# A change to a kernel

A Trainium2 kernel in raw Bass. Each change is traced through the code before it is run; then its result is given, and at the end why.

## The inputs

From the reference program:

~~~python
D_MODEL = 1024
BATCH = 1
SEQ = 1024
DEPTH = 1
DEC_BATCH = 1
DEC_SEQ = 64
PAST_LEN = 256
CHUNK = 64
N_META = 16
D_CONV = D_MODEL // 2
CONV_WIDTH = 3
RET_HEADS = 4
RET_HEAD_DIM = 128
D_RET = RET_HEADS * RET_HEAD_DIM
D_MIX = D_CONV + D_RET
D_FF = 4 * D_MODEL
ROPE_BASE = 10000.0
NORM_EPS = 1e-6
GN_EPS = 1e-5
D_IN = 3 * D_CONV + 4 * D_RET
IN_SPLITS = (D_CONV, 2 * D_CONV, 3 * D_CONV, 3 * D_CONV + D_RET, 3 * D_CONV + 2 * D_RET, 3 * D_CONV + 3 * D_RET)
kernel_name = "hymba_shortconv_retnet_stream_step"
_drawn_inputs = setup_inputs
def setup_inputs(seed: int = 0) -> dict:
    key = jax.random.key(seed)
    ks = jax.random.split(key, 14)
    f32 = jnp.float32
    return {
        "x_prompt": jax.random.normal(ks[0], (BATCH, SEQ, D_MODEL), f32),
        "x_sample": jax.random.normal(ks[1], (DEC_BATCH, DEC_SEQ, D_MODEL), f32),
        "state_conv": jax.random.normal(ks[2], (DEPTH, DEC_BATCH, CONV_WIDTH - 1, D_CONV), f32),
        "state_ret": 0.5 * jax.random.normal(ks[3], (DEPTH, DEC_BATCH, RET_HEADS, RET_HEAD_DIM, RET_HEAD_DIM), f32),
        "meta_tokens": jax.random.normal(ks[4], (N_META, D_MODEL), f32),
        "norm_mix_w": 1.0 + 0.02 * jax.random.normal(ks[5], (DEPTH, D_MODEL), f32),
        "w_in": jax.random.normal(ks[6], (DEPTH, D_MODEL, D_IN), f32) * D_MODEL ** -0.5,
        "conv_w": jax.random.normal(ks[7], (DEPTH, CONV_WIDTH, D_CONV), f32) * CONV_WIDTH ** -0.5,
        "ret_gn_w": 1.0 + 0.02 * jax.random.normal(ks[8], (DEPTH, D_RET), f32),
        "w_out": jax.random.normal(ks[9], (DEPTH, D_MIX, D_MODEL), f32) * D_MIX ** -0.5,
        "norm_ffn_w": 1.0 + 0.02 * jax.random.normal(ks[10], (DEPTH, D_MODEL), f32),
        "w_up": jax.random.normal(ks[11], (DEPTH, D_MODEL, D_FF), f32) * D_MODEL ** -0.5,
        "w_down": jax.random.normal(ks[12], (DEPTH, D_FF, D_MODEL), f32) * D_FF ** -0.5,
        "norm_final_w": 1.0 + 0.02 * jax.random.normal(ks[13], (D_MODEL,), f32),
    }
def setup_inputs(seed=0):
    import zlib
    import numpy as np
    out = dict(_drawn_inputs(seed))
    spreads = {}
    factors = {'ret_gn_w': 21.857, 'norm_ffn_w': 10.561, 'norm_final_w': 20.413, 'state_conv': 5.04}
    for name, (base, spread) in spreads.items():
        noise = np.random.default_rng([zlib.crc32(name.encode()), seed]).standard_normal(out[name].shape)
        drawn = base * np.exp(spread * noise) if base else spread * noise
        out[name] = __import__('jax').numpy.asarray(drawn.astype(out[name].dtype))
    for name, factor in factors.items():
        out[name] = (out[name] * factor).astype(out[name].dtype)
    return out
~~~

## The kernel

This version passes the check below. Parts that the changes do not touch are left out, as marked.

~~~python
from contextlib import ExitStack
import numpy as np
import concourse.bass as bass
from concourse import mybir
F32 = mybir.dt.float32
F32R = mybir.dt.float32r
ALU = mybir.AluOpType
ACT = mybir.ActivationFunctionType
P = 128
D = 1024
SEQ = 1024
SAMPLE = 64
PAST = 256
META = 16
DC = 512
HEADS = 4
HD = 128
# ... lines 18 to 21 left out
KT = D // P
TX = META + SEQ + SAMPLE
TH = (TX + 127) // 128 * 128
TY = SEQ + SAMPLE
TP = TY + SAMPLE
TILES = (TY + P - 1) // P
XTILES = (TX + P - 1) // P
META_AT = [META - 2, META - 1, *range(META - 2)]
SB = 384
# ... lines 31 to 34 left out
UNITS = [("k", 3 * DC + DC, TX), ("q", 3 * DC, TY), ("g", 3 * DC + 3 * DC, TY),
         ("xt", 0, TY + 2), ("c", 2 * DC, TY + 2), ("b", DC, TY)]
V_OFF = 3 * DC + 2 * DC
RUNS = len(UNITS) // 2
# ... lines 39 to 41 left out
IN_BANK = {"D0": D0_BANK, "D1": D1_BANK, "P1": C21_BANK, "P6": C21_BANK, "P7": C21_BANK, "P4": C21_BANK, "P2": C11_BANK,
           "P5": C12_BANK, "P3": C12_BANK}
IN_OPENS = ["P1", "P2", "P5"]
IN_TAPS = ["P1", "P6", "P5"]
# ... lines 46 to 60 stand in the diff
BY_DVE = [s for s in STEPS if s not in BY_ACT]
KORDER = [0, 1, 2, 4, 5, 6, 7, 3]
# ... lines 63 to 68 left out
OPS = 7
P1, P2, P6, P5, P7, P4, P3 = range(OPS)
# ... lines 71 to 78 left out
W_RAW = {"A11": (0, 0), "A12": (0, 1), "A21": (1, 0), "A22": (1, 1)}
# ... lines 80 to 86 left out
UP_OPERANDS = {"P1": ("A11", "B11"), "P2": ("A12", "B21"), "P6": ("S2", "T2"), "P5": ("S1", "T1"), "P7": ("S3", "T3"),
# ... lines 88 to 109 left out
FIN_PAIRS = [(6, 7), (0, 1), (2, 3), (4, 5)]
# ... lines 111 to 114 left out
    half = HD // 2
# ... lines 116 to 122 left out
    scale = HD ** -0.5
# ... lines 124 to 134 left out
def build(nc, x_prompt, x_sample, state_conv, state_ret, meta_tokens, norm_mix_w, w_in, conv_w, ret_gn_w,
# ... lines 136 to 138 left out
    with ctx:
        base = (nc.sbuf_base + 31) // 32 * 32
        place = {"at": base}
        def region(size):
            at = place["at"]
            place["at"] = at + (size + 31) // 32 * 32
            return at
        def sb(name, shape, at, dt=F32):
            return nc.alloc_sbuf_tensor_at(name, shape, dt, offset=at)
        xt_dram = nc.dram_tensor("xt_parts", [4, P, 4, SB], F32, kind="Internal").ap()
        tx_dram = nc.dram_tensor("tx_parts", [4, P, 4, SB], F32, kind="Internal").ap()
        r1 = region(36864 + 28672 + 2 * SLOTS * 2048)
        hn_hi = sb("hn_hi", [P, KT, TX], r1, F32R)
        hn_lo = sb("hn_lo", [P, KT, TX], r1 + 36864, F32R)
# ... lines 153 to 155 left out
        r_ih = r1 + 36864 + KT * TX * 4
        r_il = r_ih + 8 * 2048
        wo_hi = sb("wo_hi", [P, KT, D], r1, F32R)
        wo_lo = sb("wo_lo", [P, KT, D], r1 + 36864, F32R)
# ... lines 160 to 177 left out
        hw = sb("hw", [P, 2, D], r_fl)
        parts = [fo_hraw[:, 2, :], fo_hraw[:, 3, :], fo_hraw[:, 4, :], fo_raw[:, 4, :]]
        squares = sb("squares", [P, D], r_fh + 5 * 2048)
# ... lines 181 to 189 stand in the diff
        assert r_il + 6 * 2048 + 544 + 512 <= r_fl + SLOTS * 2048
        r2 = region(KT * (TP + TY) * 4)
        r_mid = r2 + KT * TP * 4
        xr = sb("xr", [P, 4, D], r_mid + HEADS * TY * 4)
# ... lines 194 to 199 stand in the diff
        mid = sb("mid", [P, KT, TY], r_mid)
        mid_hi = sb("mid_hi", [P, KT, TP], r2, F32R)
        mid_lo = sb("mid_lo", [P, KT, TY], r2 + KT * TP * 4, F32R)
        mid_lo_raw = sb("mid_lo_raw", [P, KT, TY], r2 + KT * TP * 4)
        place["at"] = r2 + KT * (TP + TY) * 4
        ident = sb("ident", [P, P], region(512))
        bn = sb("bn", [P, 4, 6], region(96))
        mv = sb("mv", [P, 2], region(8))
        gs = sb("gs", [P, 3, 4], region(48))
# ... lines 209 to 215 stand in the diff
        r_f1 = region(512)
        f1_parts = sb("f1_parts", [P, P], r_f1, F32R)
# ... lines 218 to 224 left out
        cos_t = sb("cos_t", [P, TX], region(TX * 4))
        sin_t = sb("sin_t", [P, TX], region(TX * 4))
        qT = sb("qT", [P, SEQ + P], region((SEQ + P) * 4))
        kT = sb("kT", [P, SEQ + P], region((SEQ + P) * 4))
# ... lines 229 to 231 left out
        v8 = sb("v8", [P, HEADS, HD], region(2048))
        r_kd = region(2048)
        kd = sb("kd", [P, 4, HD], r_kd)
        sm = sb("sm", [P, 4, P], r_kd)
        r_on = region(2048)
        on = sb("on", [P, 4, HD], r_on)
# ... lines 238 to 241 left out
        i_raw = {name: sb(f"i_raw_{name}", [P, 512], i_low[name]) for name in I_LO}
        i_lo = {name: sb(f"i_lo_{name}", [P, 512], i_low[name], F32R) for name in I_LO if name not in ("A11", "A12")}
# ... lines 244 to 251 stand in the diff
        pp = [ctx.enter_context(nc.psum_tensor(f"pp{n}", [P, 1024], F32)) for n in range(4)]
        ps = [pp[n // 2][:, n % 2 * 512:n % 2 * 512 + 512] for n in range(8)]
        def T1(t):
            return (1, 4) if t == 2 else [(2, 5), (6, 7)][t % 2]
        RET = [6, 7]
        def sem(name):
            return ctx.enter_context(nc.semaphore(name))
# ... lines 259 to 267 stand in the diff
        v_done = sem("v_done")
# ... lines 269 to 276 left out
        xn_ready = sem("xn_ready")
        xt_done = sem("xt_done")
        hn_hi_ready = sem("hn_hi_ready")
        hn_ready = sem("hn_ready")
        raw_in = [sem(f"raw_in{n}") for n in range(4)]
# ... lines 282 to 288 stand in the diff
        blk_done = sem("blk_done")
        in_tap = sem("in_tap")
        in_sum = sem("in_sum")
        ev_dve = sem("ev_dve")
        ev_act = sem("ev_act")
        hpart_step = sem("hpart_step")
        hpart_sum = sem("hpart_sum")
        hpart_out = sem("hpart_out")
        tx_in = {name: sem(f"tx_in_{name}") for name in ("T1", "T2", "T3", "T4")}
        tx_hi_ready = sem("tx_hi_ready")
        tx_ready = sem("tx_ready")
        ret_done = sem("ret_done")
# ... lines 301 to 371 left out
        w_out_t = w_out[0].rearrange("(k p) n -> p k n", p=P)
        w_down_t = w_down[0].rearrange("(k p) n -> p k n", p=P)
        meta_d, xp_d, xs_d = meta_tokens, x_prompt[0], x_sample[0]
        def x_rows(t):
            lo, hi = t * P, min((t + 1) * P, TX)
            out = []
            for src, a, b in ((xp_d, 0, SEQ), (xs_d, SEQ, TY), (meta_d[META - 2:META, :], TY, TY + 2), (meta_d[0:META - 2, :], TY + 2, TX)):
                s, e = max(lo, a), min(hi, b)
                if s < e:
                    out.append((src[s - a:e - a, :], s - lo, e - s))
            return out
# ... lines 383 to 385 left out
            return min(P, TX - t * P)
# ... lines 387 to 393 stand in the diff
        def n_act(name):
# ... lines 395 to 397 left out
        def blk(i, r, name):
            return i * (RUNS * NB) + (r + 1) * NB + BLOCKS.index(name) + 1
# ... lines 400 to 403 left out
        def n_part(names, i, r, name):
            return i * (RUNS * len(names)) + r * len(names) + names.index(name) + 1
        def evd(i, name):
            return NX + i * NX + EV_DVE.index(name) + 1
# ... lines 408 to 458 left out
        def x_part(name, k, low):
            if name in XT:
                return (xt_lo if low else xt_hi)[:, XT[name], k, :]
            half, col = {"B11": (0, 0), "B21": (1, 0), "T1": (0, SB), "B22": (1, SB)}[name]
# ... lines 463 to 469 left out
        LOW, HIGH = slice(0, 512), slice(512, 1024)
# ... lines 471 to 475 left out
        def _(sp):
# ... lines 477 to 483 stand in the diff
                half = 4 * (name[2] == "2")
                sp.dma_start(i_raw[name][:, :].rearrange("p (k c) -> p k c", k=4),
                             w_in_t[:, half:half + 4, bass.ds(off, P)]).then_inc(iw_in[name], 16)
            def load_next(i, r, name):
                if r + 1 < RUNS:
                    load_in(i, r + 1, name)
                else:
                    load_in(i, 0, name, P)
# ... lines 492 to 500 left out
            def state_out(i):
                sp.wait_ge(ret_dve, 1 + i * len(BY_DVE) + n_dve("UC"))
                sp.dma_start(new_ret_sample[0, 0, bass.ds(i, 1), :, :].rearrange("a p c -> p (a c)"), s_new[:, :]).then_inc(s_new_out, 16)
            def state_end(i):
# ... lines 505 to 511 stand in the diff
            for k in range(3, KT):
# ... lines 513 to 519 stand in the diff
                if t == 5:
                    sp.dma_start(cos_t[:, :], c_cos).then_inc(rope_in, 16)
                    sp.dma_start(sin_t[:, :], c_sin).then_inc(rope_in, 16)
# ... lines 523 to 529 stand in the diff
            sp.wait_ge(v_done, 6)
# ... lines 531 to 571 stand in the diff
            for m in range(4, 2 * KT):
                sp.wait_ge(wo_ready, m - 3)
                load_out(m)
            sp.wait_ge(ev_dve, NX + NX * HEADS)
            sp.wait_ge(ret_dve, 1 + len(BY_DVE) * HEADS)
            sp.wait_ge(s_new_out, 1 + 16 * HEADS)
            sp.wait_ge(s_end_out, 1 + 16 * HEADS)
            sp.dma_start(h[:, 0:2, :], xp_d[0:2 * P, :].rearrange("(t p) n -> p t n", p=P)).then_inc(h_in, 16)
            sp.dma_start(normw[:, :], norm_ffn_w[0:1, :].broadcast_to([P, D])).then_inc(normw_in, 16)
# ... lines 581 to 589 left out
            def load_w(g, name, at):
                a, half = W_RAW[name]
                sp.dma_start(fo_raw[:, at, :].rearrange("p (k c) -> p k c", k=4),
                             w_up_t[:, 4 * half:4 * half + 4, bass.ds((g * 2 + a) * P, P)]).then_inc(ww_in[name], 16)
            def load_d(g, name, dst):
                k, nh = {"B11": (0, 0), "B12": (0, 1), "B21": (1, 0), "B22": (1, 1)}[name]
                src = w_down_t[:, bass.ds(g * 2 + k, 1), nh * 512:nh * 512 + 512].rearrange("p a c -> p (a c)")
                sp.dma_start(dst, src).then_inc(dr_in[name], 16)
            def load_xt(i, name):
                dst = xt_part(name, xt_raw, mid_lo_raw)
# ... lines 600 to 641 left out
            def store(p, sl):
                t = FIN[p]
                dst = y_prompt[0, t * P:(t + 1) * P, :] if t < SEQ // P else y_sample[0]
# ... lines 645 to 654 left out
            for n in range(4):
# ... lines 656 to 671 stand in the diff
                          "S2": (0, "P1"), "S4": (0, "P2")}[name]
                act.wait_ge(blk_done, blk(i, r + before[0], before[1]))
# ... lines 674 to 680 stand in the diff
                act.activation(tx_part(name, False), tx_raw_part(name), ACT.Copy).then_inc(tx_hi_ready, 1)
            def root(t):
# ... lines 683 to 686 left out
                act.activation(junk[0:n, :], xr[0:n, t % 4, :], ACT.Square, accum_out=small[0:n, t % 4, 0:1]).then_inc(ss_ready, 1)
                act.wait_ge(ss_ready, t + 1)
                act.activation(small[0:n, t % 4, 1:2], small[0:n, t % 4, 0:1], ACT.Sqrt, scale=1.0 / D,
                               bias=eps[0:n, :]).then_inc(sd_ready, 1)
# ... lines 691 to 697 stand in the diff
                hi_half(t, 0)
# ... lines 699 to 717 stand in the diff
            root(1)
# ... lines 719 to 729 left out
            for t in range(2, XTILES):
                if t + 2 < XTILES:
                    hi_parts(t + 2)
# ... lines 733 to 740 stand in the diff
                act.wait_ge(blk_done, blk(i, r, name))
                if name == "P1":
                    act.wait_ge(iw_sum, n_part(I_SUM, i, r, "S3"))
                act.activation(i_taps[name][:, 0:SB], ps[IN_BANK[name]][:, 0:SB], ACT.Copy).then_inc(in_tap, 1)
# ... lines 745 to 764 left out
            def take_step(i, name):
# ... lines 766 to 768 left out
                if name == "kC":
# ... lines 770 to 772 left out
                    act.activation(kdC[0:SAMPLE, 1, :], bank[0:SAMPLE, 0:HD], ACT.Copy,
                                   scale=hc[0:SAMPLE, C_KSAMP:C_KSAMP + 1]).then_inc(ret_act, 1)
                elif name in ("kA", "kB"):
                    act.activation(kd[:, :, :], bank[:, :].rearrange("p (c e) -> p c e", c=4), ACT.Copy,
                                   scale=hc[:, C_KDEC:C_KDEC + 1]).then_inc(ret_act, 1)
# ... lines 778 to 781 left out
            def tap0(i, j):
                a, w, off = [(0, SB, META - 2), (SB, SB, META - 2 + SB), (DIRECT, DW, META - 2 + DIRECT)][j]
                if j == 0:
                    act.wait_ge(ev_dve, evd(i, "c.C11"))
                    act.wait_ge(ret_done, i * NS + n_step("oB"))
                    act.wait_ge(head_in, 16 * 5 * (i + 1))
                    act.activation(u[:, META + SEQ:META + SEQ + 2], hist[:, :], ACT.Copy).then_inc(act_step, 1)
                    act.wait_ge(act_step, i + 1)
                else:
                    act.wait_ge(ev_dve, evd(i, "c.C12"))
                ins = act.activation(vm(i, a, w), u[:, off:off + w], ACT.Copy, scale=cw[:, 0:1])
                if j == 2:
                    ins = act.activation(vm(i, SEQ, SAMPLE), u[:, META + SEQ:META + SEQ + SAMPLE], ACT.Copy, scale=cw[:, 0:1])
                ins.then_inc(tap0_ready, 1)
            def split_out(m):
                act.wait_ge(raw_in[m % 4], 16 * (m // 4 + 1))
                if m == 0:
# ... lines 799 to 805 stand in the diff
                    act.wait_ge(blk_done, blk(HEADS - 1, 2, "P6" if k < 2 else "P7"))
                elif k == 3:
                    act.wait_ge(ev_dve, evd(HEADS - 1, "b.D1"))
                elif k == 7:
                    act.wait_ge(ret_dve, 1 + len(BY_DVE) * HEADS)
                elif k > 4:
                    act.wait_ge(blk_done, blk(HEADS - 1, 2, "P4"))
                act.activation(mid_hi[:, k, 0:TY], mid[:, k, :], ACT.Copy).then_inc(mix_hi_ready, 1)
            def run(i, r, first, last):
                more = not (last and r + 1 == RUNS)
# ... lines 816 to 826 stand in the diff
                w_high(i, r, "S1")
                if first and r == 0:
# ... lines 829 to 831 left out
                steps("P1")
# ... lines 833 to 835 left out
                steps("P2")
# ... lines 837 to 843 left out
                steps("D1")
                take_tap(i, r, "P6")
                if more:
# ... lines 847 to 854 stand in the diff
                    if last:
# ... lines 856 to 862 stand in the diff
                    evict(i, "xt", "C22")
                    steps("P7")
# ... lines 865 to 873 stand in the diff
            iteration(0, True, False)
# ... lines 875 to 885 stand in the diff
                act.wait_ge(ht_done, p + 1)
                for b in range(2):
                    act.activation(mid_hi[:, 4 * b:4 * b + 4, t * P:t * P + n],
                                   ps[HT_PAIRS[p % 2][b]][:, 0:4 * n].rearrange("p (k c) -> p k c", k=4),
                                   ACT.Copy).then_inc(ht_hi_ready, 1)
# ... lines 891 to 1128 left out
        def _(dve):
# ... lines 1130 to 1140 left out
            def w_low(i, r, name):
                dve.wait_ge(iw_hi, n_part(I_HI, i, r, name))
                uses = {"A21": "S1", "A22": "S2", "S3": "S2", "S2": "S4"}
                if name in uses:
                    dve.wait_ge(iw_sum, n_part(I_SUM, i, r, uses[name]))
                if name == "A11":
                    dve.wait_ge(blk_done, blk(i, r - 1, "P6"))
                elif name == "A12":
                    dve.wait_ge(blk_done, blk(i, r - 1, "P3"))
                dve.tensor_tensor(i_lo[name][:, :], i_raw[name][:, :], i_hi[name][:, :].bitcast(F32), ALU.subtract).then_inc(iw_ready, 1)
# ... lines 1151 to 1155 left out
            def tx_low(name, count):
                dve.wait_ge(tx_hi_ready, count)
                dve.tensor_tensor(tx_part(name, True), tx_raw_part(name), tx_part(name, False).bitcast(F32), ALU.subtract).then_inc(tx_ready, 1)
# ... lines 1159 to 1170 left out
            dve.memset(on[:, :, :], 0.0).then_inc(warm_ready, 1)
            def normed(t):
# ... lines 1173 to 1183 stand in the diff
                lo_half(t, 0)
# ... lines 1185 to 1192 stand in the diff
                dve.tensor_tensor(dst[:, at:at + n], bank[:, 0:n], cos_t[:, col:col + n], ALU.mult)
                dve.wait_ge(ev_dve, before)
# ... lines 1195 to 1204 stand in the diff
            wv_lo_part(2)
            normed(1)
# ... lines 1207 to 1226 left out
                    dve.tensor_tensor(ps[C11_BANK][:, 0:SB], ps[C11_BANK][:, 0:SB], i_taps["P1"][:, 0:SB], ALU.add).then_inc(in_sum, 1)
# ... lines 1228 to 1235 left out
                    dve.tensor_tensor(ps[C12_BANK][:, 0:SB], ps[C12_BANK][:, 0:SB], i_taps["P6"][:, 0:SB], ALU.add).then_inc(in_sum, 1)
# ... lines 1237 to 1258 left out
            def conv(i, j):
                dve.wait_ge(tap0_ready, i * 3 + j + 1)
                if j == 2:
                    dve.tensor_copy(ncp[:, bass.ds(i, 1), :].rearrange("p a c -> p (a c)"), u[:, META + SEQ - 2:META + SEQ])
                    dve.tensor_copy(ncs[:, bass.ds(i, 1), :].rearrange("p a c -> p (a c)"), u[:, TX:TX + 2])
                a, w, off = [(0, SB, META - 2), (SB, SB, META - 2 + SB), (DIRECT, DW, META - 2 + DIRECT)][j]
                for tap in (1, 2):
                    ins = dve.scalar_tensor_tensor(vm(i, a, w), u[:, off + tap:off + tap + w], cw[:, tap:tap + 1], vm(i, a, w), ALU.mult, ALU.add)
                    if j == 2:
                        at = META + SEQ + tap
                        ins = dve.scalar_tensor_tensor(vm(i, SEQ, SAMPLE), u[:, at:at + SAMPLE], cw[:, tap:tap + 1], vm(i, SEQ, SAMPLE),
                                                       ALU.mult, ALU.add)
                    link(ins)
            def take_step(i, name):
# ... lines 1273 to 1296 left out
                elif name in ("oC", "oA", "oB"):
# ... lines 1298 to 1314 left out
                    for c in range(w):
                        dst = onC[0:n, :] if name == "oC" else on[:, c, :]
# ... lines 1317 to 1319 left out
                elif name in ("tC", "tA", "tB"):
                    dve.wait_ge(ev_act, i * len(EV_ACT) + len(EV_ACT))
                    col, n = {"tC": (SEQ, SAMPLE), "tA": (0, 512), "tB": (512, 512)}[name]
                    dve.scalar_tensor_tensor(vm(i + 4, col, n), bank[:, 0:n], gnw[:, 0:1], vm(i + 4, col, n),
                                             ALU.mult, ALU.mult).then_inc(ret_dve, 1)
# ... lines 1325 to 1331 stand in the diff
                dve.tensor_tensor(mid_hi[:, k, TY:TP], mid[:, k, SEQ:TY], mid_hi[:, k, SEQ:TY].bitcast(F32), ALU.subtract)
                dve.tensor_tensor(mid_lo[:, k, 0:SEQ], mid[:, k, 0:SEQ], mid_hi[:, k, 0:SEQ].bitcast(F32), ALU.subtract).then_inc(mix_ready, 1)
            def run(i, r, first, last):
                more = not (last and r + 1 == RUNS)
                def steps(place):
                    for name in AFTER.get((r, place), []):
# ... lines 1338 to 1351 stand in the diff
                if r != 1:
                    evict(i, "kxc"[r], "C11")
                steps("P2")
# ... lines 1355 to 1357 left out
                steps("D1")
# ... lines 1359 to 1364 left out
                steps("P6")
                steps("P5")
                if first and r == 0:
                    tx_low("T4", 4)
# ... lines 1369 to 1382 stand in the diff
                    w_low_next(i, r, "A12")
                if r == 1:
                    block_sum(i, r, "C12")
                if r == 0:
                    evict(i, "q", "C21")
# ... lines 1388 to 1397 stand in the diff
                    evict(i, "b", "D1")
            def iteration(i, first, last):
# ... lines 1400 to 1407 left out
                iteration(i, False, False)
# ... lines 1409 to 1420 stand in the diff
                if p == 4:
# ... lines 1422 to 1430 left out
                for nh in range(2):
                    sl = slice(nh * 512, nh * 512 + 512)
# ... lines 1433 to 1448 left out
            def ht_lo(p):
                t = OUT_TILES[p]
                n = rows(t)
                for b in range(2):
                    dve.wait_ge(ht_hi_ready, 2 * p + b + 1)
                    sl = (slice(None), slice(4 * b, 4 * b + 4), slice(t * P, t * P + n))
                    last = dve.tensor_tensor(mid_lo[sl], ps[HT_PAIRS[p % 2][b]][:, 0:4 * n].rearrange("p (k c) -> p k c", k=4),
# ... lines 1456 to 1685 left out
        def _(pool):
            def pair_parts(n):
# ... lines 1688 to 1691 left out
                def part(i):
                    return parts[i].rearrange("p (k c) -> p k c", k=4)
# ... lines 1694 to 1702 left out
                pool.tensor_tensor(parts[2], parts[1], parts[2], ALU.subtract).then_inc(part_step, 1)
                pool.wait_ge(part_step, 7 * n + 6)
                pool.tensor_tensor(parts[1], parts[1], parts[0], ALU.subtract).then_inc(part_step, 1)
# ... lines 1706 to 1733 stand in the diff
                pool.wait_ge(iw_sum, n_part(I_SUM, i, r, "S3"))
# ... lines 1735 to 1740 stand in the diff
                b12 = do_hraw[:, P7, :]
# ... lines 1742 to 1748 left out
                pool.tensor_tensor(d["T1"], b12, d["B11"], ALU.subtract).then_inc(d_sum, 1)
# ... lines 1750 to 1755 left out
                pool.tensor_tensor(f_s["S3"], a21, a11, ALU.subtract).then_inc(f_sum_pool, 1)
                pool.wait_ge(fr_ready, 6 * g + 6)
                pool.tensor_tensor(f_s["S1"], a21, a22, ALU.add).then_inc(f_sum_pool, 1)
                pool.wait_ge(f_sum_pool, 4 * g + 1)
                pool.tensor_tensor(f_s["S2"], a22, f_s["S3"], ALU.add).then_inc(f_sum_pool, 1)
                pool.wait_ge(f_sum_pool, 4 * g + 3)
                pool.tensor_tensor(f_s["S4"], a12, f_s["S2"], ALU.subtract).then_inc(f_sum_pool, 1)
# ... lines 1763 to 1765 left out
                pool.tensor_tensor(w["S3"], w["A11"], w["A21"], ALU.subtract).then_inc(ww_sum, 1)
# ... lines 1767 to 1769 left out
                pool.tensor_tensor(w["S2"], w["A22"], w["S3"], ALU.subtract).then_inc(ww_sum, 1)
# ... lines 1771 to 1773 left out
                pool.tensor_tensor(w["S4"], w["A12"], w["S2"], ALU.subtract).then_inc(ww_sum, 1)
                pool.wait_ge(prod_done, NPROD * g + n_prod(P4, 3))
                pool.tensor_tensor(w["S1"], w["A21"], w["A22"], ALU.add).then_inc(ww_sum, 1)
# ... lines 1777 to 1781 left out
            pool.memset(qT[:, TY:SEQ + P], 0.0)
            pool.memset(smC[:, :], 0.0)
# ... lines 1784 to 1789 stand in the diff
            for n in range(PAIRS):
# ... lines 1791 to 1802 left out
        def _(pe):
            def passes(out, a_hi, a_lo, b_hi, b_lo, start, stop, again=False):
                pe.matmul(out, a_hi, b_hi, start=start, stop=False, skip_group_check=again)
                pe.matmul(out, a_hi, b_lo, start=False, stop=False, skip_group_check=again)
                return pe.matmul(out, a_lo, b_hi, start=False, stop=stop, skip_group_check=again)
# ... lines 1808 to 1822 left out
            def v_part(t, ks):
                n = xrows(t)
                out = ps[t % 2 * 3][0:n, :]
                for k in ks:
# ... lines 1827 to 1830 left out
                    if t == 0 and k == 0:
# ... lines 1832 to 1834 left out
                        pe.wait_ge(hn_ready, 1)
                        pe.matmul(out, hn_lo[:, 0, 0:P], wv_hi[:, 0, :], start=False, stop=False)
# ... lines 1837 to 1843 stand in the diff
            pe.wait_ge(warm_ready, 1)
# ... lines 1845 to 1852 stand in the diff
            v_part(0, range(0, 3))
# ... lines 1854 to 2219 left out
~~~

## The check

Each version is built for the chip and then run in the instruction-level simulator with its race detector on. The run must end, and the outputs must be finite and agree with the reference within bounds. A version can fail by a data race, a semaphore race, a deadlock, NaN or inf, wrong values, a read of memory that it has not written, or a refusal by the build. The simulator fills memory that was never written with NaN and refuses most reads of bytes that still belong to an earlier tile.

## Change 1, to the kernel above

~~~diff
--- before.py
+++ after.py
@@ -46,15 +46,15 @@
 IN_SUMS = ["C11", "C22", "C12"]
 I_RAW = ["A11", "A12", "A21", "A22"]
 I_SUM = ["S3", "S1", "S2", "S4"]
-I_HI = ["A11", "A12", "A21", "S3", "A22", "S1", "S2", "S4"]
+I_HI = ["A11", "A12", "A21", "A22", "S3", "S1", "S2", "S4"]
 I_LO = ["A11", "A12", "A21", "A22", "S2", "S1", "S3", "S4"]
 EV_DVE = ["k.D0", "k.C11", "q.D1", "q.C22", "q.C21", "k.C12", "c.D0", "c.C11", "c.C12", "b.C21", "b.C22", "b.D1"]
 EV_ACT = ["g.D0", "g.C11", "xt.D1", "xt.C22", "g.C12", "xt.C21"]
 PIECES = 3
-OUT_RING = ["A11", "A12", "A21", "S3"]
+X_ORDER = [0, 3, 1, 4, 2, 5, 6, 7, 8]
 AFTER = {(1, "D0"): ["kC"], (1, "P1"): ["kA"], (1, "P2"): ["UC"], (1, "D1"): ["UA"], (1, "P6"): ["sC"], (1, "P5"): ["sA", "oC"],
-         (1, "P7"): ["oA"], (1, "P4"): ["kB"], (2, "D0"): ["tC"], (2, "P1"): ["UB"], (2, "P2"): ["tA"], (2, "D1"): ["sB"],
-         (2, "P6"): ["oB"], (2, "P3"): ["tB"]}
+         (1, "P7"): ["oA"], (1, "P4"): ["kB"], (2, "D0"): ["tC"], (2, "P1"): ["UB"], (2, "P2"): ["tA", "sB"], (2, "D1"): ["oB"],
+         (2, "P7"): ["tB"]}
 STEPS = [name for place in AFTER.values() for name in place]
 NS = len(STEPS)
 BY_ACT = ["kC", "kA", "kB"]
@@ -181,9 +181,7 @@
         y_more = sb("y_more", [P, 2, D], r_fl + 5 * 2048)
         y_first = [sb("y_first0", [P, D], r_do + P5 * 2048), sb("y_first1", [P, D], r_do + OPS * 2048 + P5 * 2048)]
         assert P7 == P5 + 1
-        norm_row = sb("norm_row", [KT, P], r_ih + 7 * 2048)
         i_hi = {name: sb(f"i_hi_{name}", [P, 512], r_ih + 2048 * n, F32R) for n, name in enumerate(I_HI)}
-        assert I_HI[7] == "S4"
         i_low = {name: r_il + 2048 * n for n, name in enumerate(["A11", "A12", "A21", "A22", "S3", "S4"])}
         hc = sb("hc", [P, NCONST], r_il + 6 * 2048)
         s_new = sb("s_new", [P, HD], r_il + 6 * 2048 + 544)
@@ -194,6 +192,7 @@
         wv_hi = sb("wv_hi", [P, KT, 512], r2, F32R)
         wv_lo = sb("wv_lo", [P, KT, 512], r2 + KT * 2048, F32R)
         wv_raw = sb("wv_raw", [P, KT, 512], r2 + KT * 2048)
+        normx = sb("normx", [P, D], r2 + 2 * KT * 2048)
         tx_hi = {name: sb(f"tx_hi_{name}", [P, 4, SB], r2 + 12288 * n, F32R) for n, name in enumerate(["T2", "T3", "T4"])}
         tx_lo = {name: sb(f"tx_lo_{name}", [P, 4, SB], r2 + 12288 * n + 6144, F32R) for n, name in enumerate(["T2", "T3", "T4"])}
         tx_raw = {name: sb(f"tx_raw_{name}", [P, 4, SB], r2 + 12288 * n + 6144) for n, name in enumerate(["T2", "T3", "T4"])}
@@ -209,7 +208,7 @@
         small = sb("small", [P, 4, 4], region(64))
         fin = sb("fin", [P, TILES, 4], region(TILES * 16))
         eps = sb("eps", [P, 1], region(4))
-        norm_col = sb("norm_col", [P, KT], region(KT * 4))
+        region(KT * 4)
         gnw = sb("gnw", [P, 1], region(4))
         cw = sb("cw", [P, 3], region(12))
         hist = sb("hist", [P, 2], region(8))
@@ -244,8 +243,9 @@
         i_lo["A11"] = i_hi["S2"]
         i_lo["A12"] = i_hi["S4"]
         i_taps = {name: i_raw[{"P1": "A11", "P6": "S2", "P5": "S1"}[name]] for name in IN_TAPS}
-        raw = [i_raw[name] for name in OUT_RING]
-        h_parts = [buf[:, a:a + 512] for buf in (qT, kT) for a in (0, 512)]
+        raw = [buf[:, a:a + 512] for buf in (cos_t, sin_t) for a in (0, 512)]
+        late_parts = [sb(f"late_part{n}", [P, 512], at)[:, :] for n, at in enumerate([r_kd, r_on, i_low["S1"], i_low["S2"]])]
+        h_parts = [[buf[:, a:a + 512] for buf in (qT, kT) for a in (0, 512)], late_parts]
         place["at"] = r3
         h = sb("h", [P, TILES, D], region(TILES * D * 4))
         assert max(end2, place["at"]) <= nc.sbuf_usable_end, (end2, place["at"], nc.sbuf_usable_end)
@@ -259,9 +259,7 @@
         eps_ready = sem("eps_ready")
         warm_ready = sem("warm_ready")
         pad_ready = sem("pad_ready")
-        row_in = sem("row_in")
-        row_done = sem("row_done")
-        col_ready = sem("col_ready")
+        normx_in = sem("normx_in")
         wv_in = [sem(f"wv_in{n}") for n in range(KT)]
         wv_hi_ready = sem("wv_hi_ready")
         wv_lo_ready = sem("wv_lo_ready")
@@ -282,7 +280,6 @@
         wo_hi_ready = sem("wo_hi_ready")
         wo_ready = sem("wo_ready")
         iw_in = {name: sem(f"iw_in_{name}") for name in I_RAW}
-        iw_scaled = sem("iw_scaled")
         iw_sum = sem("iw_sum")
         iw_hi = sem("iw_hi")
         iw_ready = sem("iw_ready")
@@ -387,7 +384,7 @@
         X_COUNT = []
         seen = [0] * 4
         for t in range(XTILES):
-            seen[t % 4] += 16 * len(x_rows(t))
+            seen[t % 4] += 16 * len(x_rows(X_ORDER[t]))
             X_COUNT.append(seen[t % 4])
         def n_step(name):
             return STEPS.index(name) + 1
@@ -477,7 +474,7 @@
             def load_x(t):
                 if t >= 4:
                     sp.wait_ge(xt_done, 2 * (t - 3))
-                for src, at, n in x_rows(t):
+                for src, at, n in x_rows(X_ORDER[t]):
                     sp.dma_start(xr[at:at + n, t % 4, :], src).then_inc(x_in[t % 4], 16)
             def load_in(i, r, name, more=0):
                 off = i * P + (UNITS[2 * r + (name[1] == "2")][1] + more)
@@ -505,7 +502,7 @@
                 sp.wait_ge(ret_dve, 1 + i * len(BY_DVE) + n_dve("UB"))
                 sp.dma_start(new_ret_prompt[0, 0, bass.ds(i, 1), :, :].rearrange("a p c -> p (a c)"), st[:, 8 % 5, :]).then_inc(s_end_out, 16)
             load_x(0)
-            sp.dma_start(norm_row[:, :], norm_mix_w[0, :].rearrange("(k p) -> k p", k=KT)).then_inc(row_in, 16)
+            sp.dma_start(normx[:, :], norm_mix_w[0:1, :].broadcast_to([P, D])).then_inc(normx_in, 16)
             for k in range(3):
                 load_wv(k)
             load_x(1)
@@ -513,7 +510,7 @@
                 load_wv(k)
             load_x(2)
             load_x(3)
-            for name in ("A11", "A12", "A21"):
+            for name in ("A11", "A12", "A21", "A22"):
                 load_in(0, 0, name)
             for t in range(4, XTILES):
                 load_x(t)
@@ -523,7 +520,7 @@
             for n in range(PIECES):
                 sp.wait_ge(hpart_sum, n + 1)
                 for a in range(4):
-                    sp.dma_start(tx_dram[a, :, :, n * P:(n + 1) * P], h_parts[a].rearrange("p (k c) -> p k c", k=4)).then_inc(hpart_out, 16)
+                    sp.dma_start(tx_dram[a, :, :, n * P:(n + 1) * P], h_parts[n % 2][a].rearrange("p (k c) -> p k c", k=4)).then_inc(hpart_out, 16)
             sp.wait_ge(hpart_out, 64 * PIECES)
             def load_tx(name):
                 sp.dma_start(tx_raw_part(name), tx_dram[int(name[1]) - 1]).then_inc(tx_in[name], 16)
@@ -531,41 +528,34 @@
             load_tx("T1")
             sp.wait_ge(v_done, XTILES)
             load_tx("T2")
-            load_in(0, 0, "A22")
             load_tx("T3")
             load_tx("T4")
             def load_out(m):
                 k, nh = KORDER[m // 2], m % 2
-                sp.dma_start(raw[m % 4][:, :], w_out_t[:, k, nh * 512:nh * 512 + 512]).then_inc(raw_in[m % 4], 16)
-            def run(i, r, last):
+                sp.dma_start(raw[m % 4], w_out_t[:, k, nh * 512:nh * 512 + 512]).then_inc(raw_in[m % 4], 16)
+            def run(i, r):
                 sp.wait_ge(in_sum, summed(i, r, "C11"))
-                if not last:
-                    load_next(i, r, "A11")
-                else:
-                    load_out(0)
+                load_next(i, r, "A11")
                 sp.wait_ge(iw_sum, n_part(I_SUM, i, r, "S4"))
-                if not last:
-                    load_next(i, r, "A12")
-                else:
-                    load_out(1)
+                load_next(i, r, "A12")
                 sp.wait_ge(blk_done, blk(i, r, "D1"))
-                if not last:
-                    load_next(i, r, "A21")
-                else:
-                    load_out(2)
+                load_next(i, r, "A21")
                 if r == 2:
                     state_out(i)
                     state_end(i)
-                if not last:
-                    sp.wait_ge(blk_done, blk(i, r, "P4"))
-                    load_next(i, r, "A22")
-                else:
-                    sp.wait_ge(blk_done, blk(i, r, "P7"))
-                    load_out(3)
+                sp.wait_ge(blk_done, blk(i, r, "P4"))
+                load_next(i, r, "A22")
             def iteration(i, last):
                 head_loads(i)
                 for r in range(RUNS):
-                    run(i, r, last and r + 1 == RUNS)
+                    if last and r + 1 == RUNS:
+                        sp.wait_ge(ev_dve, evd(i, "k.C12"))
+                        for m in range(4):
+                            load_out(m)
+                        state_out(i)
+                        state_end(i)
+                    else:
+                        run(i, r)
             with sp.Fori(0, HEADS - 1) as i:
                 iteration(i, False)
             iteration(HEADS - 1, True)
@@ -656,16 +646,9 @@
                 sp.wait_ge(y_out[n], 32 * ((TILES + 3 - n) // 4))
         @block.scalar
         def _(act):
-            def w_scaled(i, r, name):
-                act.wait_ge(iw_in[name], 16 * (i * RUNS + r + 1))
-                half = 4 * (name[2] == "2")
-                for k in range(4):
-                    part = i_raw[name][:, k * P:(k + 1) * P]
-                    last = act.activation(part, part, ACT.Copy, scale=norm_col[:, half + k:half + k + 1])
-                last.then_inc(iw_scaled, 1)
             def w_high(i, r, name):
                 if name in I_RAW:
-                    act.wait_ge(iw_scaled, n_part(I_RAW, i, r, name))
+                    act.wait_ge(iw_in[name], 16 * (i * RUNS + r + 1))
                 else:
                     act.wait_ge(iw_sum, n_part(I_SUM, i, r, name))
                 before = {"A12": (-1, "P2"), "A11": (-1, "P1"), "A21": (-1, "D1"), "A22": (-1, "P4"), "S3": (-1, "P7"), "S1": (-1, "P5"),
@@ -674,7 +657,6 @@
                 act.activation(i_hi[name][:, :], i_raw[name][:, :], ACT.Copy).then_inc(iw_hi, 1)
             def w_next(i, r, name):
                 i, r = (i, r + 1) if r + 1 < RUNS else (i + 1, 0)
-                w_scaled(i, r, name)
                 w_high(i, r, name)
             def tx_high(name):
                 act.wait_ge(tx_in[name], 16)
@@ -691,7 +673,8 @@
             def hi_half(t, b):
                 n = xrows(t)
                 act.wait_ge(xt_done, 2 * t + b + 1)
-                act.activation(hn_hi[:, 4 * b:4 * b + 4, t * P:t * P + n],
+                at = X_ORDER[t] * P
+                act.activation(hn_hi[:, 4 * b:4 * b + 4, at:at + n],
                                ps[T1(t)[b]][:, 0:4 * n].rearrange("p (k c) -> p k c", k=4),
                                ACT.Copy).then_inc(hn_hi_ready, 1)
             def hi_parts(t):
@@ -699,19 +682,18 @@
                 hi_half(t, 1)
             def wv_hi_part(k):
                 act.wait_ge(wv_in[k], 16)
-                act.activation(wv_hi[:, k, :], wv_raw[:, k, :], ACT.Copy, scale=norm_col[:, k:k + 1]).then_inc(wv_hi_ready, 1)
+                act.activation(wv_hi[:, k, :], wv_raw[:, k, :], ACT.Copy).then_inc(wv_hi_ready, 1)
             def take_v(t):
                 n = xrows(t)
                 act.wait_ge(v_done, t + 1)
                 if t == XTILES - 1:
                     act.wait_ge(pad_ready, 1)
-                dst = v8[0:n, :, :] if t == XTILES - 1 else mid[0:n, 0:HEADS, t * P:(t + 1) * P]
+                dst = v8[0:n, :, :] if t == XTILES - 1 else mid[0:n, 0:HEADS, X_ORDER[t] * P:X_ORDER[t] * P + P]
                 act.activation(dst, ps[t % 2 * 3][0:n, :].rearrange("p (a c) -> p a c", a=HEADS),
                                ACT.Copy).then_inc(v_taken, 1)
             act.wait_ge(eps_ready, 1)
             act.activation(small[:, 3, 3:4], eps[:, :], ACT.Sqrt)
             root(0)
-            act.wait_ge(col_ready, 1)
             for k in range(3):
                 wv_hi_part(k)
             hi_half(0, 0)
@@ -733,8 +715,7 @@
                 if t + 3 < XTILES:
                     root(t + 3)
                 if t == 6:
-                    for name in ("A11", "A12", "A21"):
-                        w_scaled(0, 0, name)
+                    for name in ("A11", "A12", "A21", "A22"):
                         w_high(0, 0, name)
                 take_v(t)
             def take_tap(i, r, name):
@@ -799,7 +780,7 @@
                     act.wait_ge(blk_done, blk(HEADS - 1, 2, "P5"))
                 if m == 8:
                     act.wait_ge(blk_done, blk(HEADS - 1, 2, "P3"))
-                act.activation(wo_hi[:, m // 2, m % 2 * 512:m % 2 * 512 + 512], raw[m % 4][:, :], ACT.Copy).then_inc(wo_hi_ready, 1)
+                act.activation(wo_hi[:, m // 2, m % 2 * 512:m % 2 * 512 + 512], raw[m % 4], ACT.Copy).then_inc(wo_hi_ready, 1)
             def mid_high(n):
                 k = KORDER[n]
                 if k < 3:
@@ -816,11 +797,11 @@
                 def steps(place):
                     for name in AFTER.get((r, place), []):
                         take_step(i, name)
+                if not (first and r == 0):
+                    w_high(i, r, "A22")
                 w_high(i, r, "S3")
                 if first and r == 0:
                     tx_high("T1")
-                w_scaled(i, r, "A22")
-                w_high(i, r, "A22")
                 if r == 1:
                     evict(i, "g", "D0")
                 steps("D0")
@@ -847,8 +828,6 @@
                     w_next(i, r, "A21")
                 if first and r == 0:
                     tx_high("T4")
-                if r == 2:
-                    steps("P6")
                 take_tap(i, r, "P5")
                 if r == 2:
                     tap0(i, 0)
@@ -856,7 +835,11 @@
                         split_out(0)
                         split_out(1)
                         mid_high(0)
+                        split_out(2)
+                        split_out(3)
                         mid_high(1)
+                    tap0(i, 1)
+                    tap0(i, 2)
                 if r == 1:
                     steps("P6")
                     steps("P5")
@@ -865,9 +848,6 @@
                     evict(i, "g", "C12")
                     evict(i, "xt", "C21")
                     steps("P4")
-                if r == 2:
-                    tap0(i, 1)
-                    tap0(i, 2)
             def iteration(i, first, last):
                 for r in range(RUNS):
                     run(i, r, first, last)
@@ -875,11 +855,10 @@
             with act.Fori(1, HEADS - 1) as i:
                 iteration(i, False, False)
             iteration(HEADS - 1, False, True)
-            for n in range(1, KT):
+            for n in range(2, KT):
                 split_out(2 * n)
                 split_out(2 * n + 1)
-                if n >= 2:
-                    mid_high(n)
+                mid_high(n)
             def ht_hi(p):
                 t = OUT_TILES[p]
                 n = rows(t)
@@ -1173,11 +1152,14 @@
                 n = xrows(t)
                 dve.wait_ge(sd_ready, t + 1)
                 link(dve.reciprocal(small[0:n, t % 4, 2:3], small[0:n, t % 4, 1:2]))
-                dve.tensor_scalar(xr[0:n, t % 4, :], xr[0:n, t % 4, :], small[0:n, t % 4, 2:3], None, ALU.mult).then_inc(xn_ready, 1)
+                if t == 0:
+                    dve.wait_ge(normx_in, 16)
+                dve.scalar_tensor_tensor(xr[0:n, t % 4, :], xr[0:n, t % 4, :], small[0:n, t % 4, 2:3], normx[0:n, :],
+                                         ALU.mult, ALU.mult).then_inc(xn_ready, 1)
             def lo_half(t, b):
                 n = xrows(t)
                 dve.wait_ge(hn_hi_ready, 2 * t + b + 1)
-                sl = (slice(None), slice(4 * b, 4 * b + 4), slice(t * P, t * P + n))
+                sl = (slice(None), slice(4 * b, 4 * b + 4), slice(X_ORDER[t] * P, X_ORDER[t] * P + n))
                 dve.tensor_tensor(hn_lo[sl], ps[T1(t)[b]][:, 0:4 * n].rearrange("p (k c) -> p k c", k=4),
                                   hn_hi[sl].bitcast(F32), ALU.subtract).then_inc(hn_ready, 1)
             def lo_parts(t):
@@ -1185,8 +1167,7 @@
                 lo_half(t, 1)
             def wv_lo_part(k):
                 dve.wait_ge(wv_hi_ready, k + 1)
-                dve.scalar_tensor_tensor(wv_lo[:, k, :], wv_raw[:, k, :], norm_col[:, k:k + 1], wv_hi[:, k, :].bitcast(F32),
-                                         ALU.mult, ALU.subtract).then_inc(wv_lo_ready, 1)
+                dve.tensor_tensor(wv_lo[:, k, :], wv_raw[:, k, :], wv_hi[:, k, :].bitcast(F32), ALU.subtract).then_inc(wv_lo_ready, 1)
             link(dve.memset(onC[:, :], 0.0))
             names = [x[0] for x in UNITS]
             def rotary(dst, bank, col, n, at, before):
@@ -1195,10 +1176,7 @@
                 dve.tensor_tensor(rot[0:64, 0:n], bank[64:128, 0:n], sin_t[0:64, col:col + n], ALU.mult)
                 link(dve.tensor_tensor(rot[64:128, 0:n], bank[0:64, 0:n], sin_t[64:128, col:col + n], ALU.mult))
                 return dve.tensor_tensor(dst[:, at:at + n], dst[:, at:at + n], rot[:, 0:n], ALU.add)
-            dve.wait_ge(row_done, 1)
-            dve.tensor_copy(norm_col[:, :], ps[1][:, 0:KT]).then_inc(col_ready, 1)
             normed(0)
-            dve.wait_ge(col_ready, 1)
             wv_lo_part(0)
             wv_lo_part(1)
             lo_half(0, 0)
@@ -1325,7 +1303,7 @@
             def split_out(m):
                 dve.wait_ge(wo_hi_ready, m + 1)
                 sl = (slice(None), m // 2, slice(m % 2 * 512, m % 2 * 512 + 512))
-                dve.tensor_tensor(wo_lo[sl], raw[m % 4][:, :], wo_hi[sl].bitcast(F32), ALU.subtract).then_inc(wo_ready, 1)
+                dve.tensor_tensor(wo_lo[sl], raw[m % 4], wo_hi[sl].bitcast(F32), ALU.subtract).then_inc(wo_ready, 1)
             def mid_low(n):
                 k = KORDER[n]
                 dve.wait_ge(mix_hi_ready, n + 1)
@@ -1338,14 +1316,13 @@
                         if name in BY_DVE:
                             take_step(i, name)
                 w_low(i, r, "A21")
-                if first and r == 0:
-                    tx_low("T1", 1)
+                w_low(i, r, "A22")
                 if r != 1:
                     evict(i, "kxc"[r], "D0")
                 steps("D0")
                 if first and r == 0:
+                    tx_low("T1", 1)
                     tx_low("T2", 2)
-                w_low(i, r, "A22")
                 steps("P1")
                 block_sum(i, r, "C11")
                 w_low(i, r, "S2")
@@ -1369,14 +1346,14 @@
                 if last and r == 2:
                     split_out(0)
                     split_out(1)
-                elif r == 2:
-                    conv(i, 0)
                 block_sum(i, r, "C22")
                 if r == 0:
                     evict(i, "q", "C22")
                 steps("P7")
                 if last and r == 2:
                     mid_low(0)
+                elif r == 2:
+                    conv(i, 0)
                 if r != 1:
                     block_sum(i, r, "C12")
                 if more:
@@ -1388,10 +1365,13 @@
                     evict(i, "k", "C12")
                 if r == 2:
                     evict(i, "c", "C12")
-                    steps("P3")
                     if last:
                         conv(i, 0)
                     evict(i, "b", "C21")
+                    if last:
+                        split_out(2)
+                        split_out(3)
+                        mid_low(1)
                     conv(i, 1)
                     evict(i, "b", "C22")
                     conv(i, 2)
@@ -1409,12 +1389,10 @@
             assert chain["n"] == start + 2 * LINKS, chain["n"] - start
             chain.update(n=start + (HEADS - 1) * LINKS, base=0)
             iteration(HEADS - 1, False, True)
-            mid_low(1)
-            for n in range(1, KT):
+            for n in range(2, KT):
                 split_out(2 * n)
                 split_out(2 * n + 1)
-                if n >= 2:
-                    mid_low(n)
+                mid_low(n)
             def residual(p):
                 t = OUT_TILES[p]
                 n = rows(t)
@@ -1706,28 +1684,29 @@
                 pool.wait_ge(part_step, 7 * n + 7)
                 pool.tensor_tensor(parts[3], parts[3], parts[1], ALU.subtract).then_inc(part_sum, 1)
             def token_parts(n):
-                def part(a):
-                    return h_parts[a].rearrange("p (k c) -> p k c", k=4)
-                pool.wait_ge(hn_ready, 2 * (n + 3) + 2)
-                if n:
-                    pool.wait_ge(hpart_out, 64 * n)
+                buf = h_parts[n % 2]
+                pool.wait_ge(hn_ready, 4 * n + 4)
+                if n >= 2:
+                    pool.wait_ge(hpart_out, 64 * (n - 1))
                 for a, (second, half) in enumerate([(0, 0), (1, 1), (1, 0), (0, 1)]):
                     sl = (slice(None), slice(4 * half, 4 * half + 4), slice((n + 3 * second) * P, (n + 3 * second + 1) * P))
-                    pool.tensor_tensor(part(a), hn_hi[sl].bitcast(F32), hn_lo[sl].bitcast(F32), ALU.add).then_inc(hpart_step, 1)
+                    pool.tensor_tensor(buf[a].rearrange("p (k c) -> p k c", k=4), hn_hi[sl].bitcast(F32), hn_lo[sl].bitcast(F32),
+                                       ALU.add).then_inc(hpart_step, 1)
                 pool.wait_ge(hpart_step, 7 * n + 4)
-                pool.tensor_tensor(h_parts[0], h_parts[2], h_parts[0], ALU.subtract).then_inc(hpart_step, 1)
+                pool.tensor_tensor(buf[0], buf[2], buf[0], ALU.subtract).then_inc(hpart_step, 1)
                 pool.wait_ge(hpart_step, 7 * n + 5)
-                pool.tensor_tensor(h_parts[2], h_parts[1], h_parts[2], ALU.subtract).then_inc(hpart_step, 1)
+                pool.tensor_tensor(buf[2], buf[1], buf[2], ALU.subtract).then_inc(hpart_step, 1)
                 pool.wait_ge(hpart_step, 7 * n + 6)
-                pool.tensor_tensor(h_parts[1], h_parts[1], h_parts[0], ALU.subtract).then_inc(hpart_step, 1)
+                pool.tensor_tensor(buf[1], buf[1], buf[0], ALU.subtract).then_inc(hpart_step, 1)
                 pool.wait_ge(hpart_step, 7 * n + 7)
-                pool.tensor_tensor(h_parts[3], h_parts[3], h_parts[1], ALU.subtract).then_inc(hpart_sum, 1)
+                pool.tensor_tensor(buf[3], buf[3], buf[1], ALU.subtract).then_inc(hpart_sum, 1)
             def weight_sums(i, r):
                 w = {name: i_raw[name][:, :] for name in I_LO}
-                pool.wait_ge(iw_scaled, n_part(I_RAW, i, r, "A21"))
+                pool.wait_ge(iw_in["A11"], 16 * (i * RUNS + r + 1))
+                pool.wait_ge(iw_in["A21"], 16 * (i * RUNS + r + 1))
                 pool.wait_ge(blk_done, blk(i, r - 1, "P7"))
                 pool.tensor_tensor(w["S3"], w["A11"], w["A21"], ALU.subtract).then_inc(iw_sum, 1)
-                pool.wait_ge(iw_scaled, n_part(I_RAW, i, r, "A22"))
+                pool.wait_ge(iw_in["A22"], 16 * (i * RUNS + r + 1))
                 pool.wait_ge(in_sum, summed(i, r - 1, "C22"))
                 pool.tensor_tensor(w["S1"], w["A21"], w["A22"], ALU.add).then_inc(iw_sum, 1)
                 pool.wait_ge(in_sum, summed(i, r - 1, "C12"))
@@ -1735,6 +1714,7 @@
                 pool.tensor_tensor(w["S2"], w["A22"], w["S3"], ALU.subtract).then_inc(iw_sum, 1)
                 pool.wait_ge(blk_done, blk(i, r - 1, "P3"))
                 pool.wait_ge(iw_sum, n_part(I_SUM, i, r, "S2"))
+                pool.wait_ge(iw_in["A12"], 16 * (i * RUNS + r + 1))
                 pool.tensor_tensor(w["S4"], w["A12"], w["S2"], ALU.subtract).then_inc(iw_sum, 1)
             def group(g):
                 d = {name: do_raw[:, D_OF[name], :] for name in D_OF}
@@ -1784,6 +1764,7 @@
             pool.memset(kdC[:, :, :], 0.0).then_inc(pad_ready, 1)
             for n in range(PIECES):
                 token_parts(n)
+            pool.wait_ge(hpart_out, 64 * PIECES)
             with pool.Fori(0, HEADS) as i:
                 for r in range(RUNS):
                     weight_sums(i, r)
@@ -1837,7 +1818,8 @@
                         continue
                     if k % 4 == 0:
                         pe.wait_ge(hn_ready, 2 * t + k // 4 + 1)
-                    last = passes(out, hn_hi[:, k, t * P:t * P + n], hn_lo[:, k, t * P:t * P + n], wv_hi[:, k, :], wv_lo[:, k, :],
+                    at = X_ORDER[t] * P
+                    last = passes(out, hn_hi[:, k, at:at + n], hn_lo[:, k, at:at + n], wv_hi[:, k, :], wv_lo[:, k, :],
                                   start=k == 0, stop=k == KT - 1)
                 if k == KT - 1:
                     last.then_inc(v_done, 1)
@@ -1845,8 +1827,6 @@
             keep_warm(4)
             keep_warm(2)
             pe.wait_ge(ident_ready, 1)
-            pe.wait_ge(row_in, 16)
-            pe.transpose(ps[1][:, 0:KT], norm_row[:, :], ident[0:KT, 0:KT]).then_inc(row_done, 1)
             keep_warm(3)
             transposed_x(0)
             keep_warm(2)
~~~

### Trace

1. Hunks in order.
- Tables: `I_HI` puts A22 before S3; `OUT_RING` goes; `X_ORDER` arrives; `AFTER` moves sB, oB, tB earlier in r = 2.
- SBUF: `norm_row` and `norm_col` go; `normx` [128,1024] at `r2 + 2*KT*2048`; `raw` becomes four 2048-byte views of `cos_t` and `sin_t`; `late_parts` lie on `r_kd`, `r_on`, `i_low["S1"]`, `i_low["S2"]`.
- Semaphores: `row_in`, `row_done`, `col_ready`, `iw_scaled` go; `normx_in` arrives.
- SP: x tiles in `X_ORDER`; A22 loaded with the first weights; w_out slices 0 to 3 loaded together in the last run.
- ACT: no weight scaling; A22 split earlier; hi halves, v and splits re-indexed; the taps and split_out(2), (3) move.
- DVE: the norm weight is multiplied into x; A22 low, conv and splits move.
- Pool: double-buffered token parts, direct `iw_in` waits. PE: column start from `X_ORDER`; the norm transpose goes.

2. Tile order. `X_ORDER = [0, 3, 1, 4, 2, 5, 6, 7, 8]` is a permutation. Position 8 stays tile 8, so the short tile (1104 - 1024 = 80 rows) keeps its position and `xrows(t)` holds for every position. `X_COUNT` uses the same permuted list as the loads. The hi write, lo write, v destination and PE read all use `X_ORDER[t]*P`. They agree.

3. Does `token_parts(n)` wait for enough? It reads tiles n and n+3, at positions 2n and 2n+1. Two increments per position give 2(2n+2) = 4n+4: 4, 8, 12 for n = 0, 1, 2. That is `pool.wait_ge(hn_ready, 4 * n + 4)`. For n = 2, buffer 0 is reused after `hpart_out` 64, while piece 1's DMAs may still be running. SP issues piece 1 only after `hpart_sum` 2. Pool computes piece 2 after piece 1, but could piece 1's increments stand in for piece 0's in that count? Piece 1's DMAs may be in flight when piece 0 is incomplete: SP waits `hpart_sum` only, with no wait for piece 0 to land. So `hpart_out >= 64` can be reached with, say, 60 increments from piece 0 and 4 from piece 1. The Trainium skill's DMA page warns of exactly this for DMAs in flight sharing one semaphore ("one semaphore per in-flight slot"). Pool's `buf[a]` write for n = 2 is then not ordered behind every read of piece 0.

4. Weight of step 3. Formerly every piece waited `64 * n` with one buffer, so piece n's DMAs were issued only after all earlier ones had landed. Now two groups can be outstanding, with one counter for both. This is a possible wait-by-different-increments fault; whether it is reported depends on overlap. Piece 1 needs positions 2 and 3 of x, plus eight Pool operations, so piece 0's stores may have landed long before on the simulated schedule.

5. `late_parts`. Next users: kd from ACT's kA, `rot` (on the bytes of `on`) from DVE's rotary of k.D0 and later `on` from oA, S1 and S2 from Pool's `weight_sums`. Pool has `pool.wait_ge(hpart_out, 64 * PIECES)`. SP has the same total wait before `load_tx`; ACT passes `tx_high("T1")` before its use, and DVE's `w_low` of A21, ahead of its first rotary, waits for the S1 sum, which Pool adds only after its own total wait. PE's `keep_warm` body is left out; the printed calls precede transposes that hn_ready 8 already implies.

6. `normx`. Its bytes are r2+32768 to r2+36864, and `r_mid` = r2 + 8*1152*4 = r2+36864, so it clears v and xr. tx T4 low (r2+30720 to r2+36864) overlaps it, but its load follows `sp.wait_ge(v_done, XTILES)`, after the last `normed`. `if t == 0: dve.wait_ge(normx_in, 16)` orders the first read. scalar_tensor_tensor takes two SBUF tensors, both starting at partition 0, plus a [P,1] scalar: legal.

7. Weights. ACT splits A11, A12, A21, A22, then S3: the new `I_HI` order. Later runs give A22 at the run start, then S3. DVE's early `w_low(A22)` waits S2; Pool's S2 needs the previous run's C12, already issued by DVE. No cycle appears. The `blk_done` start value is left out. Raw S sums wait on `iw_in` of each operand, A12 included before S4.

8. Steps. oB moves to D1; both ACT and DVE print an unconditional `steps("D1")`. tB moves to P7, and DVE has `steps("P7")`. The sequence in STEPS is unchanged. In the last run, ACT's `tap0(i, 1)` needs c.C12 from DVE. DVE's earlier split_out(0), (1) and `mid_low(0)` need ACT work placed before it. No deadlock in the printed order.

9. The new ring. SP waits `evd(i, "k.C12")`, the last rotary use of cos and sin, before loading slices 0 to 3. That closes the front end. What comes after the ring at the far end? The printed, contiguous SP lines are:
`for m in range(4, 2 * KT): sp.wait_ge(wo_ready, m - 3); load_out(m)`, then waits on `ev_dve`, `ret_dve`, `s_new_out`, `s_end_out`, then `sp.dma_start(h[:, 0:2, :], ...)`.
At m = 15 the wait is wo_ready 12. Slices 12 to 15 may then be still landing in raw[0..3], with ACT and DVE yet to read them. The four later waits cover head work only; none needs wo_ready 16.

10. Does h cover `cos_t` and `sin_t`? `place["at"] = r3` puts h over the head buffers; r3's own line is left out. Bytes: h needs 9*4096 = 36864. r_il + 6*2048 + 1056 = r1+101920 must stay below `r_fl + SLOTS * 2048`; if r_fl is the last part of r1's region, 36864+28672+4096*SLOTS >= 101920 forces SLOTS >= 9, so r1 takes at least 102400. r2 takes 71680. Together 174080; with about 208 KiB = 212992 usable, 38912 remain, 2048 beyond h. The small regions (ident 512, f1 512, fin, bn and others) take most of that, so r3 can only sit at about the start of the head buffers, below `cos_t`. The head-work waits before the h load also fit an h laid over the cos, sin, qT, kT area.

11. Overlap. With `cos_t` at r3+4448, h[:, 0:2, :] is r3 to r3+8192. raw[0] and raw[1] are r3+4448 to r3+8544; raw[2] and raw[3] start at r3+8864 and end at r3+12960. raw[0] and raw[1] are hit. The h DMA is unordered with the DMAs of slices 12 to 15 and with their reads in `act.activation(wo_hi..., raw[m % 4]...)` and `raw[m % 4], wo_hi[sl].bitcast(F32)`. The skill states that DMAs issued on one queue are not ordered with each other. The old ring lay in r1's i_raw buffers, outside h, so the waits sufficed there.

12. Weighing. The h load against the last ring slices is unordered on every schedule, granted the placement inferred in step 10. The shared `hpart_out` count is met earlier but is only possible. No wrong index or deadlock was found. The forecast is a data race, found where h is loaded over the w_out ring, with a smaller chance of a race on the token part buffers.

Verdict before the run: it fails with a data race (chance of passing: 17 in 100).

### Result

The version failed with a semaphore race.

~~~text
SemaphoreRace: SP (I-189) increments semaphore 150:hpart_out from 64 to 80 and is not ordered after Pool (I-3966)'s wait for it >= 64, which can be met by SP (I-184) (incremented it to 16), SP (I-185) (incremented it to 32), SP (I-186) (incremented it to 48), SP (I-187) (incremented it to 64) and also by SP (I-185) (incremented it to 32), SP (I-186) (incremented it to 48), SP (I-187) (incremented it to 64) and this update: on hardware the wait may pass after either.
~~~

## Why change 1 failed

Another version passed the same check. Against the failing version:

~~~diff
--- before.py
+++ after.py
@@ -290,7 +290,7 @@
         ev_act = sem("ev_act")
         hpart_step = sem("hpart_step")
         hpart_sum = sem("hpart_sum")
-        hpart_out = sem("hpart_out")
+        hpart_out = [sem(f"hpart_out{n}") for n in range(2)]
         tx_in = {name: sem(f"tx_in_{name}") for name in ("T1", "T2", "T3", "T4")}
         tx_hi_ready = sem("tx_hi_ready")
         tx_ready = sem("tx_ready")
@@ -520,8 +520,9 @@
             for n in range(PIECES):
                 sp.wait_ge(hpart_sum, n + 1)
                 for a in range(4):
-                    sp.dma_start(tx_dram[a, :, :, n * P:(n + 1) * P], h_parts[n % 2][a].rearrange("p (k c) -> p k c", k=4)).then_inc(hpart_out, 16)
-            sp.wait_ge(hpart_out, 64 * PIECES)
+                    sp.dma_start(tx_dram[a, :, :, n * P:(n + 1) * P], h_parts[n % 2][a].rearrange("p (k c) -> p k c", k=4)).then_inc(hpart_out[n % 2], 16)
+            sp.wait_ge(hpart_out[0], 128)
+            sp.wait_ge(hpart_out[1], 64)
             def load_tx(name):
                 sp.dma_start(tx_raw_part(name), tx_dram[int(name[1]) - 1]).then_inc(tx_in[name], 16)
             sp.wait_ge(v_done, 6)
@@ -562,6 +563,7 @@
             for m in range(4, 2 * KT):
                 sp.wait_ge(wo_ready, m - 3)
                 load_out(m)
+            sp.wait_ge(wo_ready, 2 * KT)
             sp.wait_ge(ev_dve, NX + NX * HEADS)
             sp.wait_ge(ret_dve, 1 + len(BY_DVE) * HEADS)
             sp.wait_ge(s_new_out, 1 + 16 * HEADS)
@@ -1687,7 +1689,7 @@
                 buf = h_parts[n % 2]
                 pool.wait_ge(hn_ready, 4 * n + 4)
                 if n >= 2:
-                    pool.wait_ge(hpart_out, 64 * (n - 1))
+                    pool.wait_ge(hpart_out[n % 2], 64 * (n // 2))
                 for a, (second, half) in enumerate([(0, 0), (1, 1), (1, 0), (0, 1)]):
                     sl = (slice(None), slice(4 * half, 4 * half + 4), slice((n + 3 * second) * P, (n + 3 * second + 1) * P))
                     pool.tensor_tensor(buf[a].rearrange("p (k c) -> p k c", k=4), hn_hi[sl].bitcast(F32), hn_lo[sl].bitcast(F32),
@@ -1764,7 +1766,8 @@
             pool.memset(kdC[:, :, :], 0.0).then_inc(pad_ready, 1)
             for n in range(PIECES):
                 token_parts(n)
-            pool.wait_ge(hpart_out, 64 * PIECES)
+            pool.wait_ge(hpart_out[0], 128)
+            pool.wait_ge(hpart_out[1], 64)
             with pool.Fori(0, HEADS) as i:
                 for r in range(RUNS):
                     weight_sums(i, r)
~~~

Piece 0's four stores and piece 1's four stores all add 16 to the single `hpart_out`. SP issues piece 1 after only `sp.wait_ge(hpart_sum, n + 1)`, so both pieces may be in flight at once. For n = 2, Pool runs `pool.wait_ge(hpart_out, 64 * (n - 1))`, a wait for 64, before it rewrites buffer 0.

The intended 64 is I-184 to I-187. The message also lets I-185 to I-187 plus I-189 meet it, so I-184's store may be unfinished. I-189 is likely piece 1's first store, since the wait on `hpart_sum` would be the instruction between.

The rule is in the message, and the DMA page gives the same one: two DMAs in flight on one semaphore can fill each other's count.

The repair gives each buffer a semaphore. The wait becomes `hpart_out[n % 2]` at `64 * (n // 2)`, again 64, which only piece 0's stores can supply: piece 2's, which raise it to 128, follow `hpart_sum` 3 and hence that Pool wait. The closing waits become 128 and 64, in place of 192. This is a cure, since the order itself is added.

By the DMA page a chip is exposed as well: Pool could overwrite bytes that a piece 0 store still reads, and `tx_dram` would receive wrong parts. Not run on a chip.

The trace in hindsight. Step 3 found the exact fault, then step 4 went wrong: "whether it is reported depends on overlap" and "piece 0's stores may have landed long before". It assumed that timing decides. The printed code shows no edge from piece 0's completion to piece 1's issue, and step 3 had already quoted that gap; nor is piece 1's issue ordered after Pool's wait, so the count is ambiguous whatever the usual timing.

Step 12 then called this "only possible" and placed a later fault above it, although that one rested on an inferred address. The `hpart_out` race lies in the first phase and needs no address at all.

The second fault named in steps 9 to 11 is absent from the passing version: `sp.wait_ge(wo_ready, 2 * KT)`, a wait for 16, now stands before the h load, where the loop left only 12. The missing wait is printed, but the overlap of h with `cos_t` and `sin_t` is likely rather than shown, and no run shows that race.

To carry over. When a change turns one staging buffer into two, check whether DMAs of both buffers can now be in flight on one shared counter; a wait for a partial total then fails to name which buffer is free, however early the older stores usually land.
